# A change to a kernel

A Trainium2 kernel in raw Bass. Each change is traced through the code before it is run; then its result is given, and at the end why.

## The inputs

From the reference program:

~~~python
D_MODEL = 1024
BATCH = 1
SEQ = 512
DEPTH = 1
GRID_W = 64
CTX_LEN = 256
N_HEADS = 16
Q_RANK = 256
KV_RANK = 128
NOPE_DIM = 64
ROPE_DIM = 32
V_DIM = 64
ROPE_THETA = 10000.0
Q_BLOCK = 128
ATTN_SCALE = (NOPE_DIM + ROPE_DIM) ** -0.5
CONV_CH = D_MODEL
CONV_WIDTH = 31
CONV_HALF = CONV_WIDTH // 2
P_HEADS = 8
N_KEYS = 128
N_EXPERTS = N_KEYS * N_KEYS
P_DK = 256
P_TOPK = 16
P_CHUNK = 128
EPS = 1e-6
OFF_Q = 0
OFF_KV = Q_RANK
OFF_CONV = Q_RANK + KV_RANK + ROPE_DIM
OFF_GATE = OFF_CONV + 2 * CONV_CH
N_IN = OFF_GATE + 2 * D_MODEL
DEPTH_2 = 2
N_MIXERS = 2
N_A = (DEPTH_2 + 1) // 2
N_B = DEPTH_2 // 2
A_HEADS = 16
A_QK_DIM = 64
A_V_DIM = 64
A_KV_RANK = 256
IDX_HEADS = 8
IDX_DIM = 64
TOPK_MAX = 256
A_SPLITS = [A_HEADS * A_QK_DIM,
            A_HEADS * A_QK_DIM + A_KV_RANK,
            A_HEADS * A_QK_DIM + A_KV_RANK + IDX_HEADS * IDX_DIM,
            A_HEADS * A_QK_DIM + A_KV_RANK + IDX_HEADS * IDX_DIM + IDX_DIM]
A_IN = A_SPLITS[-1] + IDX_HEADS
def setup_inputs(seed=0):
    out = dict(first_inputs(seed))
    for name, value in second_inputs(seed + 1).items():
        if name != "x":
            out[name + "_2"] = value
    return out
def setup_inputs(seed=0):
    import zlib
    import numpy as np
    out = dict(_drawn_inputs(seed))
    spreads = {}
    factors = {'ctx': 3.555,
     'norm1_g': 5.769,
     'q_norm_g': 8.0,
     'kv_norm_g': 8.0,
     'conv_b': 6.969,
     'conv_ln_g': 5.741,
     'conv_ln_b': 8.0,
     'ada_b_2': 3.517,
     'a_kv_norm_2': 8.0,
     'b_subln_2': 8.0}
    for name, (base, spread) in spreads.items():
        noise = np.random.default_rng([zlib.crc32(name.encode()), seed]).standard_normal(out[name].shape)
        drawn = base * np.exp(spread * noise) if base else spread * noise
        out[name] = __import__('jax').numpy.asarray(drawn.astype(out[name].dtype))
    for name, factor in factors.items():
        out[name] = (out[name] * factor).astype(out[name].dtype)
    return out
~~~

## The kernel

This version passes the check below. Parts that the changes do not touch are left out, as marked.

~~~python
from contextlib import ExitStack
import numpy as np
import concourse.bass as bass
from concourse import mybir
F32 = mybir.dt.float32
F32R = mybir.dt.float32r
U32 = mybir.dt.uint32
ACT = mybir.ActivationFunctionType
ALU = mybir.AluOpType
AX = mybir.AxisListType
P = 128
D = 1024
KC = D // P
T = 512
TC = 256
TB = T // P
KEYS = T + TC
HEADS = 16
PAIRS = HEADS // 2
NOPE, ROPE, VD = 64, 32, 64
QK = NOPE + ROPE
# ... lines 22 to 25 left out
IDX_H = 8
# ... lines 27 to 32 left out
SCALE1 = float(QK) ** -0.5
SCALE2 = 64.0 ** -0.5
IW_SCALE = float(IDX_H) ** -0.5 * 64.0 ** -0.5
ALPHA = 4.0 ** 0.25
LAM_INIT = 0.8 - 0.6 * float(np.exp(-0.3))
BUCKETS = 32
# ... lines 39 to 44 stand in the diff
R_MLA = R_GATE + 4
R_WO = R_MLA + 2
R_PW = R_WO + 2
# ... lines 48 to 63 left out
MOD_UP = 16
MODX_N = 32 + 96
# ... lines 66 to 75 left out
BIAS_Z = 640
def down_round(q):
    if q < 2 * LATE:
# ... lines 79 to 85 stand in the diff
    bias_row_dram = nc.dram_tensor("bias_row_scratch", [HEADS, P, BIAS_Z], F32)
    bias_rows = bias_row_dram.ap()
    with ExitStack() as ctx:
        def sem(name):
            return ctx.enter_context(nc.semaphore(name))
        base = (nc.sbuf_base + 127) // 128 * 128
        def at(kb, name, shape, dt=F32):
            return nc.alloc_sbuf_tensor_at(name, shape, dt, offset=base + int(kb * 1024))
# ... lines 94 to 98 left out
        X = at(56, "X", [P, KC, T])
        RH = at(72, "RH", [P, KC, T], F32R)
        RL = at(88, "RL", [P, KC, T], F32R)
# ... lines 102 to 104 left out
        t_sb = [at(112 + 2 * j, f"t_sb{j}", [P, T]) for j in range(2)]
        f_sb = [at(116 + 2 * j, f"f_sb{j}", [P, T]) for j in range(2)]
        pk = at(120, "pk", [P, PACK])
        ident = at(122.5, "ident", [P, P])
        ones = at(123, "ones", [P, P])
        MOD = at(123.5, "MOD", [P, MOD_UP, 2])
        MODX = at(123.625, "MODX", [P, MODX_N])
# ... lines 112 to 114 left out
        nmax = at(124.4375, "nmax", [P, 2])
        psum_row = at(124.5, "psum_row", [P, 2])
        rrow = at(124.5625, "rrow", [P, 2])
        lam = at(124.625, "lam", [P, 8])
        cvec = at(124.6875, "cvec", [P, 8, 4])
        shift = at(124.8125, "shift", [P, 8])
# ... lines 121 to 127 stand in the diff
        CKL = at(S + 34, "CKL", [P, KEYS], F32R)
        trig_sb = at(S + 37, "trig_sb", [P, T])
        CX = at(S + 39, "CX", [P, KC, TC])
        CH = at(S + 47, "CH", [P, KC, TC], F32R)
        CL = at(S + 55, "CL", [P, KC, TC], F32R)
# ... lines 133 to 141 stand in the diff
        gate_sb = at(S + 33, "gate_sb", [P, KC, T])
        VH = at(S + 49, "VH", [P, KC, T], F32R)
# ... lines 144 to 170 left out
        WH = [at(S + 32 + 8 * j, f"WH{j}", [P, RING, T], F32R) for j in range(2)]
        WL = [at(S + 48 + 8 * j, f"WL{j}", [P, RING, T], F32R) for j in range(2)]
        ge = [at(S + 64 + 2 * j, f"ge{j}", [P, T]) for j in range(RING)]
        wf = [at(S + 72 + 2 * j, f"wf{j}", [P, T]) for j in range(2)]
        KVH = at(S, "KVH", [P, 2, T], F32R)
# ... lines 176 to 205 left out
        ps = ctx.enter_context(nc.psum_tensor("ps", [P, 8, T], F32))
        psf = ps[:].rearrange("p b t -> p (b t)")
        def bank(b, n=T):
            return psf[:, b * T:b * T + n]
# ... lines 210 to 212 left out
        consts_in = sem("consts_in")
        x_in, ctx_in = sem("x_in"), sem("ctx_in")
        landed = [sem(f"landed{j}") for j in range(RING)]
        hi_done, lo_done, unit_done = sem("hi_done"), sem("lo_done"), sem("unit_done")
# ... lines 217 to 226 left out
        x_made = sem("x_made")
        in_evac_a, in_evac_d = sem("in_evac_a"), sem("in_evac_d")
# ... lines 229 to 236 stand in the diff
        tap_done = sem("tap_done")
        wo_evac, pw_evac, out_evac, m_hi = sem("wo_evac"), sem("pw_evac"), sem("out_evac"), sem("m_hi")
# ... lines 239 to 260 left out
        att = [{n: sem(f"{n}_{a}") for n in shared + own}
# ... lines 262 to 275 left out
        def split_hi(act, r, j):
# ... lines 277 to 279 left out
            nc.scalar.activation(w_hi[j][:], raw[j][:], ACT.Copy).then_inc(hi_done, 1)
# ... lines 281 to 286 left out
        def hi_ahead(act, r, j):
            split_hi(act, *ahead(r, j))
        def lo_ahead(dve, r, j):
            split_lo(dve, *ahead(r, j))
        def product(slot, weight_tiles, out_ap, rhs_pairs, start=True, stop=True):
            last = None
            n = len(weight_tiles)
            for x, (k, (rh, rl)) in enumerate(zip(weight_tiles, rhs_pairs)):
                nc.tensor.matmul(out_ap, w_hi[slot][:, k, :], rh, start=start and x == 0, stop=False)
                nc.tensor.matmul(out_ap, w_hi[slot][:, k, :], rl, start=False, stop=False)
                last = nc.tensor.matmul(out_ap, w_lo[slot][:, k, :], rh, start=False,
                                        stop=stop and x == n - 1)
            return last
        def slab(h, l, lo=0, n=8):
# ... lines 301 to 359 left out
        def dve_scaled(dve, tl, src, n, w, hi=None, lo=None):
# ... lines 361 to 366 left out
        def act_affine(act, tl, n, w, func, a, b, hi=None, dst=None, k0=0):
            for k in range(k0, k0 + n):
                g = tl["f"]
                act.wait_ge(norm_t, tl["t"] + 1)
                if hi is not None:
# ... lines 372 to 374 left out
                    nc.scalar.activation(f_sb[g % 2][:, 0:w], t_sb[g % 2][:, 0:w], func, bias=b(k),
                                         scale=a(k)).then_inc(norm_f, 1)
                    tl["lo"] += 1
                else:
                    nc.scalar.activation(dst(k), t_sb[g % 2][:, 0:w], func, bias=b(k),
                                         scale=a(k)).then_inc(norm_f, 1)
# ... lines 381 to 385 left out
        def pe_mean(pe, tl, src, k, made=False, b=5):
# ... lines 387 to 389 left out
            mm = nc.tensor.matmul(bank(b), ones[:], src(k), start=(k == 0), stop=(k == KC - 1))
            if k == KC - 1:
                mm.then_inc(sums_done, 1)
                tl["mean"] += 1
        def dve_centre(dve, tl, src, b=5):
# ... lines 395 to 398 left out
            for k in range(KC):
                nc.vector.tensor_tensor(src(k), src(k), rinv[:], ALU.subtract).then_inc(centred, 1)
# ... lines 401 to 420 left out
        def _(sp):
            def weights(r, j):
                sp.wait_ge(lo_done, RING * r + j + 1 - RING)
                sp.dma_start(raw[j][:].rearrange("p a b -> p (a b)"),
# ... lines 425 to 430 stand in the diff
                if q == 0:
                    sp.dma_start(X[:], x_t).then_inc(x_in, 16)
            sp.dma_start(CX[:], ctx_t).then_inc(ctx_in, 16)
            for j in range(RING):
                sp.dma_start(raw[j][:].rearrange("p a b -> p (a b)"), w_all[j]).then_inc(landed[j], 16)
            sp.dma_start(crow[:], bass.AP(c_rows.tensor, 0, [[0, P], [1, D]])).then_inc(crow_in, 16)
            def modulation(n, slot):
                sp.wait_ge(modx_used, n - 1)
                sp.dma_start(mod_in[slot][:], w_modr[n]).then_inc(mod_landed[slot], 16)
            for x in range(2):
                sp.dma_start(mod_in[x][:], w_modr[x]).then_inc(mod_landed[x], 16)
# ... lines 442 to 481 left out
        def _(pool):
# ... lines 483 to 576 left out
        def act_attention(act, tl, a):
# ... lines 578 to 595 left out
            def exponential(p, n):
                m, b = order(a)[n]
                w = (b + 1) * P
                act.wait_ge(A["mx"], 8 * p + n + 1)
                freed = 8 * p + n - 3 if a == 0 else 4 * p + n // 2 - 1
                if freed > 0:
                    act.wait_ge(A["tp"], freed)
                sc.activation(P2[n % 4][:, 0:w], ss[n % 2][:, 0:w], ACT.Exp,
                              bias=nmax[:, n % 2:n % 2 + 1],
                              accum_out=psum_row[:, n % 2:n % 2 + 1]).then_inc(A["ex"], 1)
            def turned(p, x):
                b = x % 4
                h = x // 4 if a == 0 else p % 2
                act.wait_ge(A["tp"], turns * p + x + 1)
                if b == 0 and p >= (1, 2)[a]:
                    act.wait_ge(A["pv"], 2 * p - 1 + h if a == 0 else p - 1)
                sc.activation(PT2[h][:, 0:b + 1, b * P:(b + 1) * P],
                              bank(4 + x % 2, (b + 1) * P).rearrange("p (c k) -> p c k", k=P),
                              ACT.Copy).then_inc(A["te"], 1)
# ... lines 615 to 638 left out
            for p in range(PAIRS):
                more = p + 1 < PAIRS
# ... lines 641 to 687 left out
        def act_mlp(act, tl, a, r0):
            sc, L = nc.scalar, mlp[a]
            for i in range(2):
                for n in range(16):
# ... lines 692 to 695 left out
                    sc.activation(t_sb[n % 2][:], bank(j), ACT.Relu).then_inc(L["free"], 1)
                    act.wait_ge(L["sq"], 16 * i + n + 1)
                    sc.activation(HH[:, n, :], f_sb[n % 2][:], ACT.Copy).then_inc(L["hh"], 1)
                for n in range(16):
                    hi_ahead(act, r0 + i * 8 + 4 + n // 4, n % 4)
        @block.scalar
# ... lines 702 to 708 stand in the diff
            act_squares(act, tl, xk, KC, T)
            act_root(act, tl, KC, T, 0)
            meet(act, "act", tl)
            act_affine(act, tl, KC, T, ACT.Identity, lambda k: gain[:, k, 0:1],
                       lambda k: MOD[:, k, 0:1], hi=rhk)
            act.wait_ge(ctx_in, 16)
            act_squares(act, tl, lambda k: CX[:, k, :], KC, TC)
# ... lines 716 to 721 left out
            for j in range(RING):
                hi_ahead(act, R_IN, j)
                if j < 2:
                    act.wait_ge(unit_done, j + 1)
                    sc.activation(cqT[:, j, :], bank(j), ACT.Copy).then_inc(in_evac_a, 1)
# ... lines 727 to 747 left out
            for lo, w in ((0, T), (T, TC)):
                act_squares(act, tl, lambda k: ckvT[:, lo:lo + w], 1, w)
                act_root(act, tl, 1, w, 0)
                act_affine(act, tl, 1, w, ACT.Identity, lambda k: col("kv_norm_g"), lambda k: 0.0,
                           hi=lambda k: CKH[:, lo:lo + w])
            for j in range(2):
                act.wait_ge(gate_out[j], 16 * 8)
# ... lines 755 to 800 stand in the diff
            centred_y = act_centred(act, tl)
            def swish(k):
                act_affine(act, tl, 2, T, ACT.Silu, lambda k: col("conv_ln_g", k),
                           lambda k: col("conv_ln_b", k), hi=lambda k: VH[:, k, :], k0=k)
            hi_ahead(act, R_WO, 0)
            act_squares(act, tl, lambda k: yk(k), 4, T, centred_y)
            hi_ahead(act, R_WO, 1)
# ... lines 808 to 820 left out
            act.dma_start(SK[:], sub_keys).then_inc(keys_in, 16)
# ... lines 822 to 824 left out
            for n in range(8):
                hi_ahead(act, R_PW + n // 4, n % 4)
                act.wait_ge(pw_evac, n + 1)
                sc.activation(RH[:, n, :], Mg[:, n, :], ACT.Copy).then_inc(m_hi, 1)
# ... lines 829 to 835 left out
            def scores_out(g):
                act.wait_ge(sc_done, g + 1)
                sc.activation(sc_sb[g][:].rearrange("p b k -> p (b k)"), bank(6 + g % 2),
                              ACT.Copy).then_inc(sc_evac, 1)
            def queries_out(i, r):
                for j in range(RING):
# ... lines 842 to 846 left out
                    sc.activation(qs[g % 2][:], bank(4 + g % 2), ACT.Copy).then_inc(q_ready, 1)
# ... lines 848 to 994 left out
        def dve_mod(dve, slot, times, at_col):
            dve.wait_ge(mod_landed[slot], 16 * times)
            nc.vector.scalar_tensor_tensor(mod_in[slot][:], mod_in[slot][:], 1.0, crow[:], ALU.mult, ALU.mult,
                                           accum_out=at_col).then_inc(modx_used, 1)
# ... lines 999 to 1235 left out
        def dve_mlp(dve, tl, a, r0):
# ... lines 1237 to 1240 left out
            for i in range(2):
                for n in range(16):
# ... lines 1243 to 1249 left out
                    v.tensor_tensor(HL[:, n, :], f_sb[n % 2][:], HH[:, n, :].bitcast(F32),
                                    ALU.subtract).then_inc(L["hl"], 1)
                for n in range(16):
                    lo_ahead(dve, r0 + i * 8 + 4 + n // 4, n % 4)
                    if n % 2:
# ... lines 1255 to 1258 left out
                        else:
                            v.tensor_tensor(Y2[:, d, :], Y2[:, d, :], bank(4 + d % 4), ALU.add).then_inc(L["acc"], 1)
                            dve.drain()
                            v.scalar_tensor_tensor(X[:, d, :], Y2[:, d, :], gain[:, d, 1:2], X[:, d, :],
                                                   ALU.mult, ALU.add).then_inc(x_made, 1)
            dve.drain()
        @block.vector
        def _(dve):
# ... lines 1267 to 1285 left out
            for j in range(RING):
                lo_ahead(dve, R_IN, j)
                if j == 2:
                    dve.wait_ge(unit_done, 3)
                    v.tensor_copy(ckvT[:, 0:T], bank(2))
                    v.tensor_copy(ckvT[:, T:KEYS], bank(5, TC))
                if j == 3:
                    dve.wait_ge(unit_done, 4)
                    v.tensor_tensor(t_sb[0][NOPE:QK], ps[NOPE:QK, 3, :], trig_sb[NOPE:QK], ALU.mult)
# ... lines 1295 to 1302 stand in the diff
                    w = pk[:, bass.ds(c * CONV_W + (_cols["conv_w"] + t), 1)]
                    y = ypad[:, c, t:t + T]
                    acc = f_sb[t % 2]
                    if t == 0:
                        dve.wait_ge(tap_done, 32 * c)
                        ins = v.tensor_scalar(acc[:], y, w, pk[:, bass.ds(c + _cols["conv_b"], 1)],
                                              ALU.mult, ALU.add)
                    elif t == 1:
                        ins = v.tensor_scalar(acc[:], y, w, None, ALU.mult)
                    else:
                        dve.wait_ge(tap_done, 32 * c + t - 1)
                        ins = v.scalar_tensor_tensor(acc[:], y, w, acc[:], ALU.mult, ALU.add)
                    ins.then_inc(tap_done, 1)
            def store_conv(c):
                dve.wait_ge(tap_done, 32 * c + CONV_W)
                v.tensor_tensor(ypad[:, c, 0:T], f_sb[0][:], f_sb[1][:], ALU.add).then_inc(tap_done, 1)
# ... lines 1319 to 1340 left out
            for j in range(RING):
                lo_ahead(dve, R_GATE + 3, j)
            dve_rinv(dve, tl, T)
            dve_scaled(dve, tl, lambda k: cqT[:, k, :], 2, T, lambda k: CQH[:, k, :], lambda k: CQL[:, k, :])
            for lo, w in ((0, T), (T, TC)):
                dve_rinv(dve, tl, w)
# ... lines 1347 to 1395 stand in the diff
            yk = lambda k: ypad[:, k, 0:T]
            vhk = lambda k: VH[:, k, :]
# ... lines 1398 to 1412 left out
            def merged_low(n):
                dve.wait_ge(m_hi, n + 1)
                v.tensor_tensor(RL[:, n, :], Mg[:, n, :], RH[:, n, :].bitcast(F32),
                                ALU.subtract).then_inc(m_lo, 1)
            for n in range(8):
# ... lines 1418 to 1425 left out
                v.tensor_tensor(Mg[:, n, :], Mg[:, n, :], f_sb[0][:], ALU.add).then_inc(pw_evac, 1)
# ... lines 1427 to 1430 left out
            for n in range(8):
                lo_ahead(dve, R_OUT + n // 4, n % 4)
                dve.wait_ge(unit_done, RING * R_OUT + n + 1)
                v.scalar_tensor_tensor(X[:, n, :], bank(n % 4), MODX[:, n:n + 1], X[:, n, :],
                                       ALU.mult, ALU.add).then_inc(out_evac, 1)
# ... lines 1436 to 1716 left out
            def scores(p, n):
                m, b = order(0)[n]
                t = 8 * p + n
                if t == 0:
                    pe.wait_ge(A["q_ev"], PAIRS)
                    pe.wait_ge(A["k_ev"], PAIRS)
                if t == 2:
                    pe.wait_ge(A["vr"], PAIRS)
                if t >= 4:
                    pe.wait_ge(A["mx"], t - 3)
                o, w = 64 * m, (b + 1) * P
                mm(bank(n % 4, w), Qa[o:o + 64, p, b * P:(b + 1) * P], Ka[o:o + 64, p, 0:w],
                   start=True, stop=True).then_inc(A["s"], 1)
            def turn(p, x):
                b, t = x % 4, 8 * p + x
                pe.wait_ge(A["pd"], t + 1)
                if t >= 2:
                    pe.wait_ge(A["te"], t - 1)
                for c in range(b + 1):
                    ins = nc.tensor.transpose(bank(4 + x % 2)[:, c * P:(c + 1) * P],
                                              P2[x % 4][:, c * P:(c + 1) * P], ident[:])
                ins.then_inc(A["tp"], 1)
            def values(p, m):
                pe.wait_ge(A["te"], 8 * p + 4 * m + 4)
                if m == 0 and p >= 2:
                    pe.wait_ge(A["ol"], p - 1)
                rows = slice(64 * m, 64 * m + 64)
                for c in range(TB):
                    ins = mm(ps[rows, 6 + p % 2, c * P:T], Va[p][:, c, rows], PT2[m][:, c, c * P:T],
                             start=(c == 0), stop=(c == TB - 1))
                ins.then_inc(A["pv"], 1)
# ... lines 1748 to 1790 left out
            def scores(p, n):
                m, b = order(1)[n]
                if n == 0:
                    pe.wait_ge(A["q_ev"], p + 1)
                    pe.wait_ge(A["k_ev"], p + 1)
                if 8 * p + n >= 2:
                    pe.wait_ge(A["mx"], 8 * p + n - 1)
                o, w = 64 * m, (b + 1) * P
                mm(bank(n % 2, w), q2[p % 2][o:o + 64, b * P:(b + 1) * P], k2[p % 2][o:o + 64, 0:w],
                   start=True, stop=True).then_inc(A["s"], 1)
            def turn(p, x):
                pe.wait_ge(A["pd"], 4 * p + x + 1)
                if 4 * p + x >= 2:
                    pe.wait_ge(A["te"], 4 * p + x - 1)
                for c in range(x + 1):
                    ins = nc.tensor.transpose(bank(4 + x % 2)[:, c * P:(c + 1) * P],
                                              P2[2 * x % 4][:, c * P:(c + 1) * P], ident[:])
                ins.then_inc(A["tp"], 1)
            def values(p):
                pe.wait_ge(A["te"], 4 * p + 4)
                pe.wait_ge(A["vr"], p + 1)
                if p:
                    pe.wait_ge(A["oh"], p)
                for c in range(TB):
                    ins = mm(ps[:, 6, c * P:T], v2[p % 2][:, c, :], PT2[p % 2][:, c, c * P:T],
                             start=(c == 0), stop=(c == TB - 1))
                ins.then_inc(A["pv"], 1)
# ... lines 1818 to 1881 left out
        def _(pe):
            tl = Tally()
            mm = nc.tensor.matmul
# ... lines 1885 to 1907 left out
            with pe.Fori(0, 4) as i:
# ... lines 1909 to 1911 left out
            pe_sums(pe, tl, 2, T)
            pe_sums(pe, tl, 1, T)
# ... lines 1914 to 1990 stand in the diff
            for n in range(8):
                if n >= 4:
# ... lines 1993 to 2006 left out
            pe.wait_ge(lo_done, RING * R_OUT + 1)
            pe.wait_ge(pw_evac, 5)
            for k in range(8):
                pe.wait_ge(m_lo, k + 1)
                ins = product(0, (k,), bank(0), main[k:k + 1], start=(k == 0), stop=(k == 7))
            ins.then_inc(unit_done, 1)
# ... lines 2013 to 2022 left out
            def scores_of(g):
# ... lines 2024 to 2028 left out
                for b in range(TB):
                    ins = mm(bank(6 + g % 2)[:, b * P:(b + 1) * P], qs[g % 2][:, b * P:(b + 1) * P],
                             SK[:, g, :], start=True, stop=True)
                ins.then_inc(sc_done, 1)
            def queries(i, r):
                for j in range(RING):
                    g = RING * i + j
                    if g >= 2:
                        pe.wait_ge(q_ready, g - 1)
                    if g == 0:
                        pe.wait_ge(root_done, tl["root"])
                        pe_fresh(pe, tl, r, j, 4, main).then_inc(unit_done, 1)
                    else:
                        pe_unit(pe, r, j, 4 + g % 2, main).then_inc(unit_done, 1)
                    if g:
                        scores_of(g - 1)
# ... lines 2045 to 2050 left out
            def down(r, par, q):
                for h in range(2):
                    pe.wait_ge(wl_done, RING * q + 2 * h + 2)
                    pe.wait_ge(lo_done, RING * r + 2 * h + 2)
                    for d in range(8):
# ... lines 2056 to 2060 left out
                        for c in (2 * h, 2 * h + 1):
                            ins = product(c, (d,), bank(4 + d % 4), [(WH[par][:, c, :], WL[par][:, c, :])],
# ... lines 2063 to 2123 left out
            for b in range(TB):
                ins = nc.tensor.transpose(bank(5)[:, b * IDX_H:(b + 1) * IDX_H],
# ... lines 2126 to 2155 left out
def rope_tables():
    rows = T // GRID_W
    r = np.repeat(np.arange(rows), GRID_W)
    c = np.tile(np.arange(GRID_W), rows)
    n = ROPE // 4
    freq = np.float32(10000.0) ** (-np.arange(n, dtype=np.float32) / np.float32(n))
    table = np.zeros((P, T), np.float32)
    for d in range(ROPE):
        ang = (r if d < ROPE // 2 else c).astype(np.float32) * freq[d % n]
        table[NOPE + d] = np.cos(ang)
        table[QK + d] = np.sin(ang) * (-1.0 if d % (2 * n) < n else 1.0)
    return table
# ... lines 2168 to 2176 left out
def kernel(**inputs):
# ... lines 2178 to 2186 left out
    swap = np.arange(ROPE) ^ (ROPE // 4)
    kr = w_in[:, 384:384 + ROPE]
    stream = [tiles(w_in[:, 0:384]), tiles(np.concatenate([zeros(D, NOPE), kr, kr[:, swap]], 1))]
    conv = tiles(w_in[:, 416:416 + 2 * D])
    stream.append(np.stack([conv[0:8], conv[8:16]], 1).reshape(16, P, 8, P))
    stream.append(tiles(w_in[:, 416 + 2 * D:416 + 4 * D]))
# ... lines 2193 to 2199 stand in the diff
    stream += [tiles(a[n][0]) for n in ("w_o_mla", "w_pw", "w_out", "w_pq")]
    up = a["u_experts"][0].reshape(P, P, 8, P).transpose(1, 3, 2, 0)
# ... lines 2202 to 2234 left out
    w_all = np.concatenate(stream, 0).reshape(-1, P, 8 * P)
    assert w_all.shape[0] == RING * (ROUNDS + 1), w_all.shape
    w_mods = tiles(a["w_mod"][0][:, 0:MOD_UP * P]).reshape(MOD_UP, P, 8 * P)
    rest = np.concatenate([a["w_mod"][0][:, MOD_UP * P:], a["ada_w_2"][0], a["ada_w_2"][1]], 1)
    w_modr = rest.T.reshape(MODX_N, P, D)
# ... lines 2240 to 2247 left out
    pack = np.concatenate(parts, 1)
    arrays = {
        "w_all": w_all, "w_mods": w_mods, "w_modr": w_modr,
# ... lines 2251 to 2257 stand in the diff
    }
    arrays = {k: np.ascontiguousarray(v) for k, v in arrays.items()}
# ... lines 2260 to 2262 left out
    build(nc, *aps, out)
# ... lines 2264 to 2266 left out
~~~

## The check

Each version is built for the chip and then run in the instruction-level simulator with its race detector on. The run must end, and the outputs must be finite and agree with the reference within bounds. A version can fail by a data race, a semaphore race, a deadlock, NaN or inf, wrong values, a read of memory that it has not written, or a refusal by the build. The simulator fills memory that was never written with NaN and refuses most reads of bytes that still belong to an earlier tile. The race detector takes semaphore waits and drains, with what follows from them, as order. Queue order serves between TensorE's matmuls and transposes, except in the row-tile case below; on another engine it does not order a compute instruction's write after an earlier compute instruction's read, whatever the distance. It also counts as data races, when nothing orders them, two engines on one PSUM bank and 32-partition quadrant, reads included; two matmuls from different row tiles of one tiling mode into one bank and quadrant; and two Pool instructions in which different Q7 cores both read or both write the same 16 partitions, the cores being counted from each operand's start partition. A wait on an engine's compute instruction covers its earlier compute instructions. Most reads of SBUF or PSUM bytes last written under another tensor's name are refused, padding included.

## Change 1, to the kernel above

~~~diff
--- before.py
+++ after.py
@@ -39,6 +39,7 @@
 GRID_W = 64
 RING = 4
 AHEAD = 3
+BLOCKS = 8 * PAIRS
 R_IN = 0
 R_CONV = 1
 R_GATE = R_CONV + 4
@@ -79,7 +80,7 @@
         return q // 2 if q % 2 == 0 else EARLY + q // 2
     return q - LATE
 SAVED_AT = [q for q in range(CHUNK_ROUNDS) if down_round(q) < EARLY]
-def build(nc, w_all, w_mods, w_modr, c_rows, x_t, ctx_t, pack, trig, sub_keys, rel_bias, bias_hot, b_lambda, out):
+def build(nc, w_all, w_mods, w_modr, c_rows, x_t, ctx_t, pack, trig, trig_q, sub_keys, rel_bias, bias_hot, b_lambda, out):
     gates_dram = nc.dram_tensor("gates_scratch", [16, P, T], F32).ap()
     peer_gate_dram = nc.dram_tensor("peer_gate_scratch", [16, P, P * 32], F32).ap()
     act_dram = nc.dram_tensor("act_scratch", [EARLY, P, RING, T], F32).ap()
@@ -121,7 +122,7 @@
         iota = at(125, "iota", [P, P])
         S = 125.5
         ypad = at(S, "ypad", [P, KC, T + 2 * HALF_W])
-        KT = [at(S + 17 + 3 * m, f"KT{m}", [P, KEYS]) for m in range(2)]
+        KT = [[at(S + kb + 3 * m, f"KT{x}_{m}", [P, KEYS]) for m in range(2)] for x, kb in enumerate((17, 70))]
         CQH = at(S + 23, "CQH", [P, 2, T], F32R)
         CQL = at(S + 27, "CQL", [P, 2, T], F32R)
         CKH = at(S + 31, "CKH", [P, KEYS], F32R)
@@ -133,9 +134,10 @@
         cqT = at(S + 63, "cqT", [P, 2, T])
         ckvT = at(S + 67, "ckvT", [P, KEYS])
         sig = [at(S + 70 + 2 * j, f"sig{j}", [P, T]) for j in range(2)]
-        QT = [at(S + 39 + 2 * m, f"QT{m}", [P, T]) for m in range(2)]
+        QT = [[at(kb + 2 * m, f"QT{x}_{m}", [P, T]) for m in range(2)] for x, kb in enumerate((S + 39, 107))]
         VT = at(S + 43, "VT", [P, KEYS])
-        Vk = at(S + 46, "Vk", [P, 6, P])
+        Vk = [at(kb, f"Vk{x}", [P, 6, P]) for x, kb in enumerate((S + 46, 104))]
+        trig2 = at(S + 80, "trig2", [P, T])
         Pm = [at(S + kb, f"Pm{j}", [P, KEYS]) for j, kb in enumerate((49, 52, 67))]
         PT = at(S + 55, "PT", [P, 6, T])
         Mg = at(S + 17, "Mg", [P, KC, T])
@@ -229,8 +231,7 @@
         sig_done, glu_done = sem("sig_done"), sem("glu_done")
         gate_free = sem("gate_free")
         gate_out = [sem(f"gate_out{j}") for j in range(2)]
-        gen_done, q_evac, k_evac, v_evac, vt_done, v_ready = (
-            sem("gen_done"), sem("q_evac"), sem("k_evac"), sem("v_evac"), sem("vt_done"), sem("v_ready"))
+        gen_mm, gen_out = sem("gen_mm"), sem("gen_out")
         s_done, max_done, exp_done, p_done, tp_done, tp_evac, pv_done, o_hi, o_lo = (
             sem("s_done"), sem("max_done"), sem("exp_done"), sem("p_done"), sem("tp_done"),
             sem("tp_evac"), sem("pv_done"), sem("o_hi"), sem("o_lo"))
@@ -425,6 +426,7 @@
                              w_all[r * RING + j]).then_inc(landed[j], 16)
             sp.dma_start(pk[:], pack).then_inc(consts_in, 16)
             sp.dma_start(trig_sb[:], trig).then_inc(consts_in, 16)
+            sp.dma_start(trig2[:], trig_q).then_inc(consts_in, 16)
             for q in range(4):
                 sp.dma_start(mod_up[q // 2][:, 4 * (q % 2):4 * (q % 2) + 4].rearrange("p m a b -> p m (a b)"),
                              w_mods[4 * q:4 * q + 4].rearrange("m p x -> p m x")).then_inc(up_in[q], 16)
@@ -702,7 +704,7 @@
         def _(act):
             tl = Tally()
             sc = nc.scalar
-            act.wait_ge(consts_in, 32)
+            act.wait_ge(consts_in, 48)
             sc.activation(cvec[:].rearrange("p a b -> p (a b)"), col("c", 0, 32), ACT.Silu).then_inc(cvec_done, 1)
             act.wait_ge(consts_made, 1)
             act.wait_ge(x_in, 16)
@@ -755,46 +757,61 @@
             act.wait_ge(crow_in, 16)
             sc.activation(crow[:], crow[:], ACT.Silu).then_inc(crow_done, 1)
             meet(act, "act", tl)
-            def keys_values(i, pp):
-                p = i * 4 + pp
-                act.wait_ge(gen_done, 4 * p + 1)
-                act.wait_ge(s_done, 8 * p)
-                sc.activation(KT[0][0:NOPE, :], psf[0:NOPE, 0:KEYS], ACT.Copy)
-                sc.activation(KT[1][0:NOPE, :], psf[NOPE:P, 0:KEYS], ACT.Copy).then_inc(k_evac, 1)
-                act.wait_ge(gen_done, 4 * p + 2)
-                act.wait_ge(vt_done, p)
-                sc.activation(VT[:], bank(2, KEYS), ACT.Copy).then_inc(v_evac, 1)
-            with act.Fori(0, 2) as i:
-                for pp in range(4):
-                    p = i * 4 + pp
-                    hi_ahead(act, R_MLA + i, pp)
-                    if pp == 0:
-                        keys_values(i, 0)
-                    act.wait_ge(vt_done, p + 1)
-                    act.wait_ge(pv_done, 2 * p)
-                    sc.activation(Vk[:].rearrange("p c k -> p (c k)"), bank(4, KEYS),
-                                  ACT.Copy).then_inc(v_ready, 1)
-                    def turned(n):
-                        act.wait_ge(tp_done, 8 * p + n + 1)
-                        if n == 0 or n == 4:
-                            act.wait_ge(pv_done, 2 * p + n // 4)
-                        sc.activation(PT[:, :, (n % 4) * P:(n % 4 + 1) * P],
-                                      bank(4, KEYS).rearrange("p (c k) -> p c k", c=6),
-                                      ACT.Copy).then_inc(tp_evac, 1)
-                    for n in range(8):
-                        act.wait_ge(max_done, 8 * p + n + 1)
-                        act.wait_ge(tp_done, 8 * p + max(n - 2, 0))
-                        sc.activation(Pm[n % 3][:], bank(2 * (n % 2), KEYS), ACT.Exp,
-                                      bias=nmax[:, n % 2:n % 2 + 1],
-                                      accum_out=psum_row[:, n % 2:n % 2 + 1]).then_inc(exp_done, 1)
-                        if n >= 2:
-                            turned(n - 2)
-                    turned(6)
-                    turned(7)
-                    if pp < 3:
-                        keys_values(i, pp + 1)
-                    act.wait_ge(pv_done, 2 * p + 2)
-                    sc.activation(RH[:, p, :], bank(6), ACT.Copy).then_inc(o_hi, 1)
+            def piece_out(p, k, b):
+                act.wait_ge(gen_mm, 8 * p + k + 1)
+                x = p % 2
+                if k == 0:
+                    sc.activation(KT[x][0][0:NOPE, 0:T], psf[0:NOPE, b * T:b * T + T], ACT.Copy)
+                    ins = sc.activation(KT[x][1][0:NOPE, 0:T], psf[NOPE:P, b * T:b * T + T], ACT.Copy)
+                elif k == 1:
+                    sc.activation(KT[x][0][0:NOPE, T:KEYS], psf[0:NOPE, b * T:b * T + TC], ACT.Copy)
+                    ins = sc.activation(KT[x][1][0:NOPE, T:KEYS], psf[NOPE:P, b * T:b * T + TC], ACT.Copy)
+                elif k == 3:
+                    sc.activation(QT[x][0][0:NOPE], psf[0:NOPE, b * T:b * T + T], ACT.Copy, scale=SCALE1)
+                    ins = sc.activation(QT[x][1][0:NOPE], psf[NOPE:P, b * T:b * T + T], ACT.Copy, scale=SCALE1)
+                elif k == 4:
+                    ins = sc.activation(VT[:, 0:T], bank(b), ACT.Copy)
+                elif k == 5:
+                    ins = sc.activation(VT[:, T:KEYS], bank(b, TC), ACT.Copy)
+                elif k == 6:
+                    ins = sc.activation(Vk[x][:, 0:4, :].rearrange("p c k -> p (c k)"), bank(b), ACT.Copy)
+                else:
+                    ins = sc.activation(Vk[x][:, 4:6, :].rearrange("p c k -> p (c k)"), bank(b, TC), ACT.Copy)
+                ins.then_inc(gen_out, 1)
+            def exponential(t):
+                act.wait_ge(max_done, t + 1)
+                if t >= 3:
+                    act.wait_ge(tp_done, 2 * (t - 2))
+                sc.activation(Pm[t % 3][:], bank(2 * (t % 2), KEYS), ACT.Exp, bias=nmax[:, t % 2:t % 2 + 1],
+                              accum_out=psum_row[:, t % 2:t % 2 + 1]).then_inc(exp_done, 1)
+            def turned(t, x):
+                act.wait_ge(tp_done, 2 * t + x + 1)
+                if t % 4 == 0 and t:
+                    act.wait_ge(pv_done, t // 2 - 1 + x)
+                b = t % 4
+                sc.activation(PT[:, 3 * x:3 * x + 3, b * P:(b + 1) * P],
+                              bank(4 + x, 3 * P).rearrange("p (c k) -> p c k", c=3), ACT.Copy).then_inc(tp_evac, 1)
+            def heads_out(p):
+                act.wait_ge(pv_done, 4 * p + 4)
+                sc.activation(RH[:, p, :], bank(6), ACT.Copy).then_inc(o_hi, 1)
+            for k in (0, 1, 3, 4, 5, 6, 7):
+                piece_out(0, k, k)
+            exponential(0)
+            exponential(1)
+            for t in range(BLOCKS):
+                p, n = t // 8, t % 8
+                turned(t, 0)
+                turned(t, 1)
+                if t + 2 < BLOCKS:
+                    exponential(t + 2)
+                if n == 0 and p:
+                    piece_out(p, 7, 7)
+                    heads_out(p - 1)
+                if n == 2:
+                    hi_ahead(act, R_MLA + p // RING, p % RING)
+                if n and n != 3 and p + 1 < PAIRS:
+                    piece_out(p + 1, n - 1, 7)
+            heads_out(PAIRS - 1)
             meet(act, "act", tl)
             act.dma_start(gate_sb[:], gates_dram[0:8].rearrange("k p t -> p k t")).then_inc(gate_in, 16)
             yk = lambda k: ypad[:, k, 0:T]
@@ -1295,8 +1312,8 @@
                     v.tensor_tensor(t_sb[1][NOPE:QK], ps[QK:P, 3, :], trig_sb[QK:P], ALU.mult)
                     dve.drain()
                     for m in range(2):
-                        v.tensor_tensor(KT[m][NOPE:QK, 0:T], t_sb[0][NOPE:QK], t_sb[1][NOPE:QK], ALU.add)
-                        v.tensor_copy(KT[m][NOPE:QK, T:KEYS], ps[NOPE:QK, 6, 0:TC])
+                        v.tensor_tensor(KT[0][m][NOPE:QK, 0:T], t_sb[0][NOPE:QK], t_sb[1][NOPE:QK], ALU.add)
+                        v.tensor_copy(KT[0][m][NOPE:QK, T:KEYS], ps[NOPE:QK, 6, 0:TC])
                     dve.drain().then_inc(in_evac_d, 1)
             def taps(c, lo, hi):
                 for t in range(lo, min(hi, CONV_W)):
@@ -1347,49 +1364,70 @@
                 dve_scaled(dve, tl, lambda k: ckvT[:, lo:lo + w], 1, w, lambda k: CKH[:, lo:lo + w],
                            lambda k: CKL[:, lo:lo + w])
             meet(dve, "dve", tl)
-            with dve.Fori(0, 2) as i:
-                for pp in range(4):
-                    p = i * 4 + pp
-                    lo_ahead(dve, R_MLA + i, pp)
-                    def queries(m):
-                        dve.wait_ge(gen_done, 4 * p + 3 + m)
-                        v.tensor_scalar(QT[m][0:NOPE], ps[0:NOPE, 7, :], SCALE1, None, ALU.mult)
-                        v.scalar_tensor_tensor(t_sb[0][NOPE:QK], ps[NOPE:QK, 7, :], SCALE1,
-                                               trig_sb[NOPE:QK], ALU.mult, ALU.mult)
-                        v.scalar_tensor_tensor(t_sb[1][NOPE:QK], ps[QK:P, 7, :], SCALE1,
-                                               trig_sb[QK:P], ALU.mult, ALU.mult)
-                        dve.drain()
-                        v.tensor_tensor(QT[m][NOPE:QK], t_sb[0][NOPE:QK], t_sb[1][NOPE:QK],
-                                        ALU.add).then_inc(q_evac, 1)
-                    def normalised(n):
-                        dve.wait_ge(exp_done, 8 * p + n + 1)
-                        v.reciprocal(rrow[:, n % 2:n % 2 + 1], psum_row[:, n % 2:n % 2 + 1])
-                        dve.drain()
-                        v.tensor_scalar(Pm[n % 3][:], Pm[n % 3][:], rrow[:, n % 2:n % 2 + 1], None,
-                                        ALU.mult).then_inc(p_done, 1)
-                    def low_part(p):
-                        dve.wait_ge(o_hi, p + 1)
-                        v.tensor_tensor(RL[:, p, :], bank(6), RH[:, p, :].bitcast(F32),
-                                        ALU.subtract).then_inc(o_lo, 1)
-                    dve.wait_ge(s_done, 8 * p)
-                    queries(0)
-                    if pp:
-                        low_part(p - 1)
-                    queries(1)
-                    for n in range(8):
-                        dve.wait_ge(s_done, 8 * p + n + 1)
-                        v.tensor_reduce(nmax[:, n % 2:n % 2 + 1], bank(2 * (n % 2), KEYS), AX.X, ALU.max,
-                                        negate=True).then_inc(max_done, 1)
-                        if n:
-                            normalised(n - 1)
-                        taps(i + 6, 8 * pp + n, 8 * pp + n + 1)
-                        if n % 2:
-                            x = 4 * pp + n // 2
-                            dve_mod(dve, x % 2, i * 8 + (x // 2 + 1), MODX[:, bass.ds(i * 16 + x, 1)])
-                    normalised(7)
-                    if pp == 3:
-                        low_part(p)
-                        store_conv(i + 6)
+            def rotated(p, b):
+                dve.wait_ge(gen_mm, 8 * p + 3)
+                v.scalar_tensor_tensor(t_sb[0][0:NOPE], ps[0:NOPE, b, :], SCALE1, trig2[0:NOPE], ALU.mult, ALU.mult)
+                v.scalar_tensor_tensor(t_sb[1][0:NOPE], ps[NOPE:P, b, :], SCALE1, trig2[NOPE:P], ALU.mult, ALU.mult)
+                dve.drain()
+                for m in range(2):
+                    rows = slice(ROPE * m, ROPE * m + ROPE)
+                    ins = v.tensor_tensor(QT[p % 2][m][NOPE:QK], t_sb[0][rows], t_sb[1][rows], ALU.add)
+                ins.then_inc(gen_out, 1)
+            def largest(t):
+                dve.wait_ge(s_done, t + 1)
+                v.tensor_reduce(nmax[:, t % 2:t % 2 + 1], bank(2 * (t % 2), KEYS), AX.X, ALU.max,
+                                negate=True).then_inc(max_done, 1)
+            def normalised(t):
+                dve.wait_ge(exp_done, t + 1)
+                v.reciprocal(rrow[:, t % 2:t % 2 + 1], psum_row[:, t % 2:t % 2 + 1])
+                dve.drain()
+                v.tensor_scalar(Pm[t % 3][:], Pm[t % 3][:], rrow[:, t % 2:t % 2 + 1], None,
+                                ALU.mult).then_inc(p_done, 1)
+            def low_part(p):
+                dve.wait_ge(o_hi, p + 1)
+                v.tensor_tensor(RL[:, p, :], bank(6), RH[:, p, :].bitcast(F32), ALU.subtract).then_inc(o_lo, 1)
+            def conv_taps(p, lo, hi):
+                taps(6 + p // 4, 8 * (p % 4) + lo, 8 * (p % 4) + hi)
+            def mod_sum(p, y):
+                n = 4 * p + y
+                dve_mod(dve, n % 2, n // 2 + 1, MODX[:, n:n + 1])
+            for m in range(2):
+                v.tensor_copy(KT[1][m][NOPE:QK], KT[0][m][NOPE:QK])
+            rotated(0, 2)
+            largest(0)
+            largest(1)
+            normalised(0)
+            for t in range(BLOCKS):
+                p, n = t // 8, t % 8
+                more = p + 1 < PAIRS
+                if t + 1 < BLOCKS:
+                    normalised(t + 1)
+                if n == 0:
+                    mod_sum(p, 0)
+                    conv_taps(p, 0, 2)
+                elif n == 1 and p:
+                    low_part(p - 1)
+                elif n == 2:
+                    lo_ahead(dve, R_MLA + p // RING, p % RING)
+                elif n == 3:
+                    mod_sum(p, 1)
+                elif n == 4:
+                    if more:
+                        rotated(p + 1, 7)
+                elif n == 5:
+                    mod_sum(p, 3)
+                elif n >= 6:
+                    conv_taps(p, n, n + 1)
+                if t + 2 < BLOCKS:
+                    largest(t + 2)
+                if n == 0:
+                    conv_taps(p, 2, 4)
+                elif n == 4:
+                    conv_taps(p, 4, 6)
+                    mod_sum(p, 2)
+                if n == 7 and p % 4 == 3:
+                    store_conv(6 + p // 4)
+            low_part(PAIRS - 1)
             dve.drain()
             v.tensor_tensor(MODX[:, 0:MLA_MODS], MODX[:, 0:MLA_MODS], col("b_mod", MOD_UP, MLA_MODS), ALU.add)
             meet(dve, "dve", tl)
@@ -1914,77 +1952,81 @@
             pe_sums(pe, tl, 1, TC)
             meet(pe, "pe", tl)
             cq = slab(CQH, CQL, 0, 2)
-            def generated(i, pp):
-                p = i * 4 + pp
-                pe.wait_ge(lo_done, RING * (R_MLA + i) + pp + 1)
-                for x in range(2):
-                    b = 2 * x
-                    pe.wait_ge(exp_done, 8 * p - 1 + x if pp else 8 * p)
-                    product(pp, (4 + x,), bank(b), [(CKH[:, 0:T], CKL[:, 0:T])])
-                    product(pp, (4 + x,), bank(b + 1, TC),
-                            [(CKH[:, T:KEYS], CKL[:, T:KEYS])]).then_inc(gen_done, 1)
-            def first_queries(i, pp):
-                product(pp, (0, 1), bank(7), cq).then_inc(gen_done, 1)
-            with pe.Fori(0, 2) as i:
-                for pp in range(4):
-                    p = i * 4 + pp
-                    if pp == 0:
-                        generated(i, 0)
-                        first_queries(i, 0)
-                    pe.wait_ge(q_evac, 2 * p + 1)
-                    product(pp, (2, 3), bank(7), cq).then_inc(gen_done, 1)
-                    pe.wait_ge(v_evac, p + 1)
-                    pe.wait_ge(tp_evac, 8 * p)
-                    for c in range(6):
-                        ins = nc.tensor.transpose(bank(4, KEYS)[:, c * P:(c + 1) * P],
+            def piece(p, k, b):
+                pp = p % RING
+                if p:
+                    pe.wait_ge(gen_out, 8 * p + k)
+                if k == 0:
+                    pe.wait_ge(lo_done, RING * R_MLA + p + 1)
+                if k in (0, 4):
+                    ins = product(pp, (4 + k // 4,), bank(b), [(CKH[:, 0:T], CKL[:, 0:T])])
+                elif k in (1, 5):
+                    ins = product(pp, (4 + k // 4,), bank(b, TC), [(CKH[:, T:KEYS], CKL[:, T:KEYS])])
+                elif k == 2:
+                    ins = product(pp, (2, 3), bank(b), cq)
+                elif k == 3:
+                    ins = product(pp, (0, 1), bank(b), cq)
+                else:
+                    if k == 6:
+                        pe.wait_ge(gen_out, 8 * p + 6)
+                    for c in range(4) if k == 6 else range(4, 6):
+                        ins = nc.tensor.transpose(bank(b)[:, c % 4 * P:(c % 4 + 1) * P],
                                                   VT[:, c * P:(c + 1) * P], ident[:])
                         if c == 0:
                             ins.then_inc(unit_done, 1)
-                    ins.then_inc(vt_done, 1)
-                    def scores(n):
-                        m, b = n // 4, n % 4
-                        if n == 0:
-                            pe.wait_ge(k_evac, p + 1)
-                            pe.wait_ge(q_evac, 2 * p + 1)
-                        elif n == 4:
-                            pe.wait_ge(q_evac, 2 * p + 2)
-                        if n >= 2:
-                            pe.wait_ge(exp_done, 8 * p + n - 1)
-                        q = QT[m][0:QK, b * P:(b + 1) * P]
-                        o = 2 * (n % 2)
-                        mm(bank(o), q, KT[m][0:QK, 0:T], start=True, stop=True)
-                        mm(bank(o + 1, TC), q, KT[m][0:QK, T:KEYS], start=True, stop=True).then_inc(s_done, 1)
-                    def turn(n):
-                        pe.wait_ge(p_done, 8 * p + n + 1)
-                        if n == 0:
-                            pe.wait_ge(v_ready, p + 1)
-                        else:
-                            pe.wait_ge(tp_evac, 8 * p + n)
-                        for c in range(6):
-                            ins = nc.tensor.transpose(bank(4, KEYS)[:, c * P:(c + 1) * P],
-                                                      Pm[n % 3][:, c * P:(c + 1) * P], ident[:])
-                        ins.then_inc(tp_done, 1)
-                    def values(m):
-                        pe.wait_ge(tp_evac, 8 * p + 4 * m + 4)
-                        if m == 0:
-                            pe.wait_ge(o_lo, p)
-                        for c in range(6):
-                            ins = mm(ps[VD * m:VD * m + VD, 6, :], Vk[:, c, VD * m:VD * m + VD],
-                                     PT[:, c, :], start=(c == 0), stop=(c == 5))
-                        ins.then_inc(pv_done, 1)
-                    for n in range(8):
-                        scores(n)
-                        if n >= 2:
-                            turn(n - 2)
-                        if n == 6:
-                            values(0)
-                    turn(6)
-                    if pp < 3:
-                        generated(i, pp + 1)
-                    turn(7)
-                    if pp < 3:
-                        first_queries(i, pp + 1)
-                    values(1)
+                ins.then_inc(gen_mm, 1)
+            def scores(t):
+                p, m, b = t // 8, t // 4 % 2, t % 4
+                if t % 8 == 0:
+                    pe.wait_ge(gen_out, 8 * p + 4 if p else 8)
+                if t >= 2:
+                    pe.wait_ge(exp_done, t - 1)
+                q = QT[p % 2][m][0:QK, b * P:(b + 1) * P]
+                o = 2 * (t % 2)
+                mm(bank(o), q, KT[p % 2][m][0:QK, 0:T], start=True, stop=True)
+                mm(bank(o + 1, TC), q, KT[p % 2][m][0:QK, T:KEYS], start=True, stop=True).then_inc(s_done, 1)
+            def turn(t, x):
+                pe.wait_ge(p_done, t + 1)
+                if t:
+                    pe.wait_ge(tp_evac, 2 * t - 1 + x)
+                for c in range(3):
+                    ins = nc.tensor.transpose(bank(4 + x)[:, c * P:(c + 1) * P],
+                                              Pm[t % 3][:, (3 * x + c) * P:(3 * x + c + 1) * P], ident[:])
+                ins.then_inc(tp_done, 1)
+            def values(h, x):
+                p, m = h // 2, h % 2
+                pe.wait_ge(tp_evac, 8 * h + 7 + x)
+                if m == 0 and x == 0:
+                    pe.wait_ge(gen_out, 8 * p + 8)
+                    if p:
+                        pe.wait_ge(o_lo, p)
+                for c in range(3 * x, 3 * x + 3):
+                    ins = mm(ps[VD * m:VD * m + VD, 6, :], Vk[p % 2][:, c, VD * m:VD * m + VD],
+                             PT[:, c, :], start=(c == 0), stop=(c == 5))
+                ins.then_inc(pv_done, 1)
+            for k in range(8):
+                piece(0, k, k)
+            scores(0)
+            scores(1)
+            for t in range(BLOCKS):
+                p, n = t // 8, t % 8
+                if n % 4 == 0 and t:
+                    values(t // 4 - 1, 0)
+                    turn(t, 0)
+                    scores(t + 2)
+                    values(t // 4 - 1, 1)
+                    turn(t, 1)
+                else:
+                    turn(t, 0)
+                    turn(t, 1)
+                    if t + 2 < BLOCKS:
+                        scores(t + 2)
+                if n == 0 and p:
+                    piece(p, 7, 7)
+                if n and p + 1 < PAIRS:
+                    piece(p + 1, n - 1, 7)
+            values(HEADS - 1, 0)
+            values(HEADS - 1, 1)
             meet(pe, "pe", tl)
             tl["lo"] += KC + KC + 4
             pe_means(pe, tl, lambda k: ypad[:, k, 0:T])
@@ -2193,7 +2235,9 @@
     uq = a["w_uq"][0].reshape(2, P, HEADS, QK)
     uq = np.concatenate([uq, uq[..., NOPE:][..., swap]], -1)
     ukv = a["w_ukv"][0].reshape(P, PAIRS, 2, NOPE + VD)
-    pair = [uq[:, :, 0::2].transpose(2, 1, 0, 3), uq[:, :, 1::2].transpose(2, 1, 0, 3),
+    even, odd = uq[:, :, 0::2].transpose(2, 1, 0, 3), uq[:, :, 1::2].transpose(2, 1, 0, 3)
+    pair = [np.concatenate([even[..., 0:NOPE], odd[..., 0:NOPE]], -1),
+            np.concatenate([even[..., NOPE:QK], odd[..., NOPE:QK], even[..., QK:P], odd[..., QK:P]], -1),
             ukv[..., 0:NOPE].reshape(P, PAIRS, 1, P).transpose(1, 0, 2, 3),
             ukv[..., NOPE:].reshape(P, PAIRS, 1, P).transpose(1, 0, 2, 3), zeros(PAIRS, P, 2, P)]
     stream.append(np.concatenate(pair, 2))
@@ -2251,7 +2295,7 @@
         "c_rows": np.concatenate([a["c"].reshape(1, D), a["c_2"].reshape(1, D)], 0),
         "x_t": a["x"][0].T.reshape(8, P, T).transpose(1, 0, 2),
         "ctx_t": a["ctx"][0].T.reshape(8, P, TC).transpose(1, 0, 2),
-        "pack": pack, "trig": rope_tables(),
+        "pack": pack, "trig": rope_tables(), "trig_q": rope_tables()[np.repeat([2, 2, 3, 3], 32) * 32 + np.tile(np.arange(32), 4)],
         "sub_keys_t": a["sub_keys"][0].reshape(16, NK, P).transpose(2, 0, 1),
         "rel_bias": a["rel_bias_2"], "bias_hot": bias_one_hot(),
         "b_lambda": a["b_lambda_2"].reshape(1, 256),
~~~

### Trace

1. Hunks in order.
 - BLOCKS = 64, and `build` gains `trig_q`.
 - KT becomes two sets (S+17, S+70). QT becomes two (S+39, 107 KB) and Vk two (S+46, 104 KB). `trig2` is new at S+80.
 - Six generation semaphores become `gen_mm` and `gen_out`.
 - SP adds a third DMA on `consts_in`, and ACT waits 48.
 - ACT, DVE and PE attention loops are unrolled. Pieces of pair p+1 go through bank 7 during pair p; turns use banks 4 and 5 by halves, values bank 6, scores banks 0-3.
 - The key-rope write targets KT[0].
 - Host `pair` regroups nope and rope columns, and `trig_q` is fed.

2. Space: KT1 takes S+70..76, QT1 107..111, Vk1 104..107, the last two below `t_sb` at 112 and above RL's end at 104. `trig2` ends at S+82 = 207.5 KB = 212480 bytes plus `base`. The Trainium skill gives about 208 KiB usable, about 212800 bytes, so about 300 remain. `nc.sbuf_base` is not printed. If the scratch lies below it, the 224 KiB limit gives about the same margin. No printed line exceeds it. Tenants of 104..112 are left out. QT1 and Vk1 are written after `meet`, under their own names, before any read.

3. Weights: `even` is [8,P,2,128]; tiles 0,1 are even and odd nope, tiles 2,3 are even rope, odd rope, even swapped, odd swapped. `piece` k=3 uses (0,1) and k=2 uses (2,3). `trig_q` takes rows 64..95 twice, then 96..127 twice: cos, cos, sin, sin. `rotated` multiplies rows 0:64 by cos and 64:128 by sin, then adds rows 0:32 for m=0 and 32:64 for m=1. The values match the earlier rotation. Each two-input operation starts both inputs on one partition.

4. `consts_in`: could 32 arrive from the wrong two DMAs? The printed ACT wait is 48, the full total, and later engines meet ACT before attention. Other waits on this semaphore, if any, stand in left-out lines; this cannot be settled from print.

5. `gen_out` is incremented by ACT and DVE, so may a wait be met by the wrong one? For p=0, `piece` k=6 waits 6: before it only ACT's k=0,1,3,4,5 and DVE's k=2 can increment, as ACT's k=6 needs `gen_mm` 7. Six means all six. `scores(0)` waits 8, all eight. For p=1, k waits 8+k, and each piece waits for its predecessor's evacuation, so increments are serial. `scores(8)` waits 12: K, rope and nope are out. No ambiguous count appears.

6. Bank 7: `piece(p,k)` starts only after k-1 was read out, by ACT or by DVE. That closes the conflict between ACT and DVE there too. At p=0 banks 0-7 are distinct, and `scores(0)`, hence all later work, waits for all eight.

7. Score banks and statistics: `scores(t)` waits `exp_done` t-1, so exp(t-2) has left the same banks. `largest(t)` rewrites nmax column t%2 after s_done t+1, hence after that exp. exp(t) rewrites psum_row; its wait max_done t+1 covers earlier DVE work, and `largest(t)` stands in iteration t-2 after `normalised(t-1)`, so the reader `normalised(t-2)` is done. For t=2, `largest(2)` follows `normalised(0)` and `(1)`. The drain inside each `normalised` protects rrow and, between rotations, `t_sb`.

8. Pm: exp(3) waits tp_done 2, both halves of turn 0; exp(63) waits 122, turns 0..60. Slots t%3 are free.

9. Turns: `turn(t,0)` waits tp_evac 2t-1, the previous half 0, bank 4; half 1 waits 2t, bank 5. `values(h,0)` waits 8h+7: at h=0, 7 is `turned(3,0)`. `values(0,1)` waits 8. For PT reuse, `turned(4,0)` waits pv_done 1 and `turned(4,1)` 2, exactly the readers of each chunk half. Columns of blocks 5..7 are written after those waits on the same queue.

10. Bank 6: values of pair p wait o_lo ≥ p and gen_out 8p+8. `heads_out(0)` waits pv_done 4, and `low_part` waits o_hi. At p=0, gen_out 8 covers the Vk transposes read from bank 6. Head 1 begins a group in quadrants 2-3 only, leaving head 0's sums.

11. Double buffers: `piece_out(p+1,0)` overwrites KT used by p-1. Its gen_mm increment follows scores(8p-1), issued at PE iteration 8p-3. Vk of p+1 is written at n=7, after values(2p-1) at t=8p. VT for p+1 is rewritten at n=5, after `piece(p,7)` at n=0. KT1's rope rows are copied by DVE before `rotated(0,2)`, whose increment is among the eight. All close through gen_mm or gen_out.

12. Deadlock, middle trip p=1. PE at t=12 runs `piece(2,3)`, waiting gen_out 19, so it needs DVE's `rotated(2,7)` at t=12. That follows `normalised(13)`, needing exp(13) from ACT iteration 11 and scores(13) from PE iteration 11: all earlier. `scores(16)` at t=14 waits gen_out 20, from ACT iteration 12. `piece(2,7)` at t=16 waits 23, from ACT iteration 15. `low_part(1)` at t=17 waits `heads_out(1)` in ACT iteration 16, which needs PE iteration 16 only. Ends: scores reach 63, `values(15,·)` and `heads_out(7)` close, then `low_part(7)`. No cycle.

13. Weight ring: `unit_done` still rises once per pair, at k=6 c==0 after the pair's last product. `hi_ahead` at n=2 prepares p+3 in the slot of p-1, long released; p+1 was split earlier. `mod_sum` runs 4p..4p+3 in order with times n//2+1, as formerly. Its n=4p now precedes `lo_ahead`; the SP loop is left out, though `modulation` runs two loads ahead.

14. Taps: per quarter 0-1, 2-3, 4-5, 6, 7, capped at 31; `store_conv` waits 32c+31. The sequence is unbroken.

15. Weighing: no printed line yields a fault. The riskiest new access is the shared bank 7 with two evacuating engines, closed by `pe.wait_ge(gen_out, 8 * p + k)`. The remaining doubts are unprinted: other `consts_in` waits, the overlays, and a margin of about 300 bytes of space. The forecast is that the version passes.

Verdict before the run: it passes the check (chance of passing: 79 in 100).

### Result

The version deadlocked.

~~~text
DeadlockException: Deadlock detected!
simulate(): machine quiescent with 20 timeline(s) still parked — deadlock:
  Core 0: DVE waits for ACT, ACT waits for DVE.
  The program has branches, so an instruction said to be still to come may never run.
  Core 0: DVE is stuck at I-6927 (TensorTensor, kernel.py:284): hi_done (Sem107) is 39 and must be >= 40. ACT I-1413 (Activation, kernel.py:281) would add 1, but comes 3
~~~

## Trying a fix

DVE is stuck at I-6927 with `hi_done` at 39, needing 40; ACT's I-1413 would supply it, and the message is cut after "comes 3". With `R_MLA` = 9 and `AHEAD` = 3, the likely item is 4*9+0+3 = 39, whose split makes 40: pair 0, n = 2. There DVE calls `lo_ahead` before `largest(4)`. ACT runs `exponential(4)` before `hi_ahead`, and it waits `max_done` 5, which only `largest(4)` gives. That is a cycle, set off by change 1's `elif n == 2:` branch and repeated in every pair. A repair must put one side's partner first. Moving `lo_ahead` behind `largest(t + 2)` matches ACT's order and leaves the exponential independent of the weight split. The waits in `low_part` and `rotated` need only ACT work that precedes any wait on the later `largest`.

~~~diff
--- before.py
+++ after.py
@@ -1408,6 +1408,4 @@
                 elif n == 1 and p:
                     low_part(p - 1)
-                elif n == 2:
-                    lo_ahead(dve, R_MLA + p // RING, p % RING)
                 elif n == 3:
                     mod_sum(p, 1)
@@ -1423,4 +1421,6 @@
                 if n == 0:
                     conv_taps(p, 2, 4)
+                elif n == 2:
+                    lo_ahead(dve, R_MLA + p // RING, p % RING)
                 elif n == 4:
                     conv_taps(p, 4, 6)
~~~

`largest(4)` now needs only `scores(4)`, so `exponential(4)` and then `hi_ahead` can finish before DVE waits for 40. The same order holds in all eight pairs. The number of splits is unchanged, and weights stay three items ahead of `piece`, so its `lo_done` wait is met. The remaining risk is hidden by this early stop: the left-out SP loop, other `consts_in` waits, overlays at 104 to 112 KB, or a race later in attention. Passing is likely. Chance of passing: 82 in 100.

The patched version passed the check.

The run confirms that the cycle is gone and no second fault follows; it was not run on a chip. The patch cures the fault with no added wait, giving up only the split's place ahead of the reduction. By the printed order, moving `hi_ahead` before `exponential(t + 2)` would also serve (not run). "needs only `scores(4)`" omits `normalised(3)`, ahead in DVE's queue. "stay three items ahead" is false: before `piece(p+1, 0)` one is spare. The item number guesses at `ahead`.

## Why change 1 failed

Each engine issues in order, so when each of two engines waits before the step that the other one needs, neither step is reached. Before the change `hi_ahead(act, R_MLA + i, pp)` and `lo_ahead(dve, R_MLA + i, pp)` both opened the trip, ahead of its exponentials and reductions. A chip would hang too: the Trainium skill's TensorE page makes ACT and DVE strict FIFO, and its hang page lists unsatisfiable waits as a cause (not run).

The trace in hindsight. Step 12 went wrong. It looked at t = 12, 14, 16 and 17, in pairs 1 and 2, and pronounced "No cycle", but left out n = 2, the only trip of each pair with a weight split. Its claim that every dependency is earlier was tested only on chains that start at `piece`, `scores` and `low_part`. Its "needs PE iteration 16 only" is too narrow as well: on ACT `heads_out(1)` stands behind `exponential(18)`, which needs DVE's `largest(18)`; that one is harmless, since `largest(18)` comes in DVE's trip 16, before `low_part(1)`. Step 15's "no printed line yields a fault" falls with step 12.

Step 13 did visit "`hi_ahead` at n=2", yet asked only whether the ring slot was free and whether p+1 was split earlier. It did not ask what stands before each half of the split on its own engine. Writing the two queues of that trip side by side would have shown it; in the patched version the split stands behind `exponential(t + 2)` on ACT and behind `largest(t + 2)` on DVE.

The other counts recheck: 19, 20 and 23 for `gen_out`, and 122 for `tp_done`.

To carry over. When a change re-interleaves two in-order engines that wait on each other through two semaphores, write both queues side by side for each trip that contains such a pair, and check that the two waits do not each precede the step that the other engine needs.
